# A change to a kernel

A Trainium2 kernel in raw Bass. Each change is traced through the code before it is run; then its result is given, and at the end why.

## The inputs

From the reference program:

~~~python
D_MODEL = 2048
BATCH = 1
SEQ = 256
DEPTH = 2
N_MIXERS = 4
WIDTH = D_MODEL
EPS = 1e-6
CONV_WIDTH = 31
HG_HEAD_DIM = 128
HG_HEADS = WIDTH // HG_HEAD_DIM
HG_CHUNK = 64
DA_HEAD_DIM = 128
DA_HEADS = WIDTH // (2 * DA_HEAD_DIM)
DA_V_DIM = 2 * DA_HEAD_DIM
ROPE_THETA = 500000.0
ROPE_DIM = DA_HEAD_DIM // 4
Q_BLOCK = 128
FN_GROUPS = 8
FN_GROUP_DIM = WIDTH // FN_GROUPS
N_CONV = len(range(0, DEPTH, N_MIXERS))
N_HGRN = len(range(1, DEPTH, N_MIXERS))
N_DIFF = len(range(2, DEPTH, N_MIXERS))
N_FNET = len(range(3, DEPTH, N_MIXERS))
DEPTH_2 = 1
NUM_MIXERS = 2
ATT_HEAD_DIM = 64
ATT_Q_HEADS = D_MODEL // ATT_HEAD_DIM
ATT_KV_HEADS = ATT_Q_HEADS // 8
ATT_GROUP = ATT_Q_HEADS // ATT_KV_HEADS
WINDOW = 128
ATT_BLOCK = WINDOW
ROPE_THETA_2 = 10000.0
QKV_WIDTH = (ATT_Q_HEADS + 2 * ATT_KV_HEADS) * ATT_HEAD_DIM
SSM_D_INNER = 2 * D_MODEL
SSM_HEAD_DIM = 64
SSM_HEADS = SSM_D_INNER // SSM_HEAD_DIM
SSM_GROUPS = 8
SSM_HEADS_PER_GROUP = SSM_HEADS // SSM_GROUPS
def setup_inputs(seed=0):
    out = dict(first_inputs(seed))
    for name, value in second_inputs(seed + 1).items():
        if name != "x":
            out[name + "_2"] = value
    return out
def setup_inputs(seed=0):
    import zlib
    import numpy as np
    out = dict(_drawn_inputs(seed))
    spreads = {}
    factors = {'conv_norm': 3.629,
     'conv_dw_b': 2.884,
     'conv_ln_g': 4.503,
     'conv_ln_b': 5.29,
     'hgrn_o_norm': 5.939,
     'mixer_norm_2': 8.0,
     'ffn_norm_2': 6.002,
     'attn_q_norm_2': 8.0,
     'attn_k_norm_2': 8.0,
     'attn_sinks_2': 41.104}
    for name, (base, spread) in spreads.items():
        noise = np.random.default_rng([zlib.crc32(name.encode()), seed]).standard_normal(out[name].shape)
        drawn = base * np.exp(spread * noise) if base else spread * noise
        out[name] = jnp.asarray(drawn.astype(out[name].dtype))
    for name, factor in factors.items():
        out[name] = (out[name] * factor).astype(out[name].dtype)
    return out
~~~

## The kernel

This version passes the check below. Parts that the changes do not touch are left out, as marked.

~~~python
from contextlib import ExitStack
import numpy as np
import concourse.bass as bass
from concourse import mybir
F32 = mybir.dt.float32
F32R = mybir.dt.float32r
I32 = mybir.dt.int32
ACT = mybir.ActivationFunctionType
ALU = mybir.AluOpType
AX = mybir.AxisListType
P = 128
D = 2048
S = 256
TB = S // P
KT = D // P
GC = 512
CK = 2
CPG = KT // CK
SLOTS = 4
# ... lines 20 to 25 left out
HPG = GC // P
HD = 64
# ... lines 28 to 54 left out
        self.last = {k: i for i, (k, c) in enumerate(self.seq) if c == chunks - 1}
# ... lines 56 to 80 left out
def is_first(j):
    return isinstance(j, int) and j == 0
class Hooks(dict):
    def put(self, tick, step):
        self.setdefault(tick, []).append(step)
        return self
    def later(self, ticks):
        return Hooks({t - ticks: steps for t, steps in self.items() if t >= ticks})
    def with_(self, other):
        for t, steps in other.items():
            self.setdefault(t, []).extend(steps)
        return self
def build(nc, t, out):
    ph = phases()
    ctx = ExitStack()
    with ctx:
        def sb(stack, name, shape, dt=F32):
            return stack.enter_context(nc.sbuf_tensor(name, shape, dt))
        def sem(name):
            return ctx.enter_context(nc.semaphore(name))
        raw = sb(ctx, "raw", [P, SLOTS, CK, GC])
# ... lines 102 to 144 left out
        qtok = sb(hs, "qtok", [P, TB, GC])
        aftok = sb(hs, "aftok", [P, TB, GC])
        abtok = sb(hs, "abtok", [P, TB, GC])
        vtok = sb(hs, "vtok", [P, TB, GC])
        sz = sb(hs, "sz", [P, TB, GC])
        qT = sb(hs, "qT", [P, HPG, S])
        kf = sb(hs, "kf", [P, HPG, S])
        kb = sb(hs, "kb", [P, HPG, S])
        Bc = sb(hs, "Bc", [P, HPG, S])
        Xc = sb(hs, "Xc", [P, HPG, S])
        E = sb(hs, "E", [P, 2, 2, HPG, S])
# ... lines 156 to 160 left out
        gate_rows = (qtok, aftok, abtok, sz)
# ... lines 162 to 185 left out
        T = ctx.enter_context(nc.psum_tensor("T", [P, 4, 512], F32))
        T01 = T[:, 0:2, :]
        T23 = T[:, 2:4, :]
        def gate_banks(k):
            return T01 if k % 2 else T23
        raw_in = [sem(f"raw_in{s}") for s in range(SLOTS)]
        hi_ready, split_ready, chunk_used = sem("hi_ready"), sem("split_ready"), sem("chunk_used")
        pair_free = [sem("pair_free0"), sem("pair_free1")]
        small_in, table_in, x_in = sem("small_in"), sem("table_in"), [sem(f"x_in{k}") for k in range(4)]
        const_ready, feat_in, xT_in = sem("const_ready"), sem("feat_in"), [sem(f"xT_in{k}") for k in range(4)]
        norm0_in = sem("norm0_in")
        powers_in = sem("powers_in")
        lb_diff, lb_ready = sem("lb_diff"), sem("lb_ready")
        x_done = sem("x_done")
        n_sq, n_ms, n_std, n_rstd, n_T, n_hi, n_lo = (sem(f"norm_{s}") for s in ("sq", "ms", "std", "rstd", "T", "hi", "lo"))
        c_a, c_sg, c_v, c_T, c_pad, c_tap = (sem(f"conv_{s}") for s in ("a", "sg", "v", "T", "pad", "tap"))
# ... lines 202 to 209 stand in the diff
        a_cs, a_ang, a_ev, a_sq, a_ss, a_std, a_rp, a_T, a_cp = (
            sem(f"att_{s}") for s in ("cs", "ang", "ev", "sq", "ss", "std", "rope", "T", "cp"))
        a_s, a_sm, a_m, a_p, a_inv, a_n, a_pt, a_ptc, a_o, a_hi, a_lo = (
            sem(f"att_{s}") for s in ("s", "sm", "m", "p", "inv", "n", "pt", "ptc", "o", "yhi", "ylo"))
        def probabilities(h):
            return sm[:, h, P:2 * P], sm[:, h, 2 * P:4 * P]
# ... lines 216 to 218 left out
        f_g, f_q, f_M, f_h, f_l = (sem(f"ffn_{s}") for s in ("g", "quarters", "moved", "hi", "lo"))
        out_ready, out_done, half_done = sem("out_ready"), sem("out_done"), sem("half_done")
        def own_block(t, a, b):
            return t[a * QUARTER:(a + 1) * QUARTER, :, :].rearrange("p t (k b i) -> p t k b i", k=HPG, b=4)[:, :, :, b, :]
        def turned_block(t, a, b):
            return t[b * QUARTER:(b + 1) * QUARTER, :, :].rearrange("p k (t a i) -> p t k a i", t=TB, a=4)[:, :, :, a, :]
        def rounded(ap):
            return ap.bitcast(F32)
        def flat(ap):
            return ap.rearrange("p a b -> p (a b)")
# ... lines 229 to 236 left out
        def _(sp):
# ... lines 238 to 246 left out
            def stream(name, j, source, hooks=None):
                base = ph[name].base(j)
                for i, (k, c) in enumerate(ph[name].seq):
                    for f in (hooks or {}).get(i, ()):
                        f()
                    n, slot, _ = slots(base, i)
                    W, col = source(k)
                    if not (isinstance(n, int) and n < SLOTS):
                        sp.wait_ge(split_ready, n - SLOTS + 1)
                    sp.dma_start(raw[:, slot, :, :], W[c * CK * P:(c + 1) * CK * P, bass.ds(col, GC)]
                                 .rearrange("(k p) n -> p k n", p=P)).then_inc(raw_in[slot], 16)
            W = t["conv_w_in"][0]
            def ab(j):
                at = Hooks()
                if is_first(j):
# ... lines 262 to 264 left out
                stream("conv_ab", j, lambda k: (W, k * D + j * GC), at)
# ... lines 266 to 268 left out
            stream("conv_z", 0, lambda k: (W, 2 * D + k * GC))
            stream("conv_out", 0, lambda k: (t["conv_w_out"][0], k * GC))
            with sp.Fori(0, 4) as j:
                stream("hgrn", j, lambda k: (t["hgrn_w_in"][0], k * D + j * GC))
            stream("hgrn_z", 0, lambda k: (t["hgrn_w_in"][0], 4 * D + k * GC))
            stream("hgrn_out", 0, lambda k: (t["hgrn_w_out"][0], k * GC))
            stream("kv_q", 0, lambda k: (t["attn_w_qkv_2"][0], (k - 1) * GC if k else D))
# ... lines 276 to 288 left out
        def _(pool):
            nc.gpsimd.memset(eps[:, 0:1], EPS).then_inc(const_ready, 1)
            nc.gpsimd.memset(eps[:, 1:2], LN_MIN).then_inc(const_ready, 1)
            nc.gpsimd.memset(ones[:, :], (QUARTER * D) ** -0.5).then_inc(const_ready, 1)
# ... lines 293 to 298 left out
            for n in range(FIRST_LOWS, ph["conv_out"].chunk0):
                pool.wait_ge(hi_ready, n + 1)
                slot = n % SLOTS
                nc.gpsimd.tensor_tensor(w_lo[:, slot, :, :], raw[:, slot, :, :], rounded(w_hi[:, slot, :, :]),
                                        ALU.subtract).then_inc(split_ready, 1)
                if n >= 32 and n % 16 == 2 and n < 80:
# ... lines 305 to 313 stand in the diff
                    pool.wait_ge(hi_ready, n + 1)
                    nc.gpsimd.tensor_tensor(w_lo[:, n % SLOTS, :, :], raw[:, n % SLOTS, :, :], rounded(w_hi[:, n % SLOTS, :, :]),
                                            ALU.subtract).then_inc(split_ready, 1)
            for j in range(FJ):
                pool.wait_ge(f_q, j + 1)
                if j:
                    pool.wait_ge(f_l, j)
                for a in range(4):
                    for b in range(4):
                        last = nc.gpsimd.tensor_copy(turned_block(fT, a, b), own_block(fq, a, b))
                last.then_inc(f_M, 1)
        @block.tensor
        def _(pe):
            def transposes(dst, src, done):
                for q in range(4):
                    for tb in range(TB):
                        at = (q % 2) * S + tb * P
                        last = nc.tensor.transpose(dst[:, q // 2, at:at + P], src[:, tb, q * P:(q + 1) * P], ident[:, :])
                last.then_inc(done, 1)
            def stream(name, j, hi, lo, hooks=None, need=None):
                p = ph[name]
                base = p.base(j)
                for i, (k, c) in enumerate(p.seq):
                    n, slot, _ = slots(base, i)
                    if need is not None and k == 0:
                        need(c)
                    if c == 0 and not (isinstance(p.use(j, k), int) and p.use(j, k) == 0):
                        pe.wait_ge(pair_free[p.pair(k)], 2 * p.use(j, k))
                    pe.wait_ge(split_ready, n + 1)
                    ends = name == "down" and i == len(p.seq) - 1
                    for kk, tb in ((0, 0), (1, 0), (0, 1), (1, 1)) if ends else ((0, 0), (0, 1), (1, 0), (1, 1)):
                        kt = c * CK + kk
                        o, a = acc[:, p.pair(k), tb, :], slice(tb * P, (tb + 1) * P)
                        nc.tensor.matmul(o, hi[:, kt, a], w_hi[:, slot, kk, :], start=kt == 0, stop=False)
                        nc.tensor.matmul(o, hi[:, kt, a], w_lo[:, slot, kk, :], start=False, stop=False)
                        last = nc.tensor.matmul(o, lo[:, kt, a], w_hi[:, slot, kk, :], start=False,
                                                stop=kt == p.chunks * CK - 1)
                        if ends and (kk, tb) == (1, 0):
                            last.then_inc(half_done, 1)
                        if (kk, tb) == (0, 1):
                            for f in (hooks or {}).get(i - 0.5, ()):
                                f()
                    last.then_inc(chunk_used, 1)
                    for f in (hooks or {}).get(i, ()):
                        f()
            def x_turn(s, k, free=None):
# ... lines 360 to 364 left out
                transposes(T01, x[:, :, group_columns(k)], n_T)
# ... lines 366 to 373 left out
            def v_turn(j):
                if is_first(j):
                    pe.wait_ge(small_in, 16)
                pe.wait_ge(c_v, j + 1)
                if not is_first(j):
                    pe.wait_ge(c_pad, 2 * j)
                transposes(T01, atok, c_T)
            def ab(j):
                if is_first(j):
                    stream("conv_ab", j, h_hi, h_lo, None, normed(0))
                else:
                    stream("conv_ab", j, h_hi, h_lo, Hooks().put(2 if is_first(j - 1) else 4, lambda: v_turn(j - 1)))
# ... lines 386 to 389 left out
            def z_turn(k):
# ... lines 391 to 395 left out
                transposes(T01, sg, c_zT)
            def quarter(i):
                return slice(i * QUARTER, (i + 1) * QUARTER)
            def mean(q0, q1):
                pe.wait_ge(c_tap, q1 * GROUP_TAPS)
                for kt in range(4 * q0, 4 * q1):
                    last = nc.tensor.matmul(T[quarter(kt % 4), 3, 0:S], ones[:, 0:QUARTER], cy[:, kt, :], start=kt < 4, stop=kt >= KT - 4)
                last.then_inc(c_msum, 1)
            def fold_mean():
                pe.wait_ge(c_mcopy, 1)
                nc.tensor.matmul(T[:, 3, 0:S], ones[:, :], ln_std[:, :], start=True, stop=True).then_inc(c_mean, 1)
            def variance(q):
                pe.wait_ge(c_sq, q + 1)
                for i in range(4):
                    last = nc.tensor.matmul(T[quarter(i), 2, 0:S], ones[:, 0:QUARTER],
# ... lines 411 to 413 left out
            def fold_variance():
                pe.wait_ge(c_vcopy, 1)
                nc.tensor.matmul(T[:, 2, 0:S], ones[:, :], ln_rstd[:, :], start=True, stop=True).then_inc(c_vfold, 1)
            at = Hooks().put(4, lambda: v_turn(3))
            for k in range(3):
                at.put(8 * k + 12, lambda k=k: z_turn(k))
            at.put(14, lambda: mean(0, 3)).put(24.5, lambda: mean(3, 4)).put(25, fold_mean)
            for q in range(4):
                at.put((26, 27, 27.5, 28)[q], lambda q=q: variance(q))
            at.put(28.5, fold_variance)
# ... lines 424 to 438 stand in the diff
                for h in range(HPG):
                    for b in range(2):
                        if s == 1:
                            last = nc.tensor.matmul(T[:, h // 2, (h % 2) * S + b * P:(h % 2) * S + b * P + P],
                                                    e[:, 0, h, b * P:(b + 1) * P], e[:, 1, h, (1 - b) * P:(2 - b) * P],
                                                    start=True, stop=True)
                            continue
                        for i in range(2):
                            at = (2 * b + i) * HB
                            to = (2 * b + 1 - i) * HB if s == 2 else at
                            g, q = (e[:, 1, h, at:at + HB], qT[:, h, to:to + HB]) if s == 0 else (e[:, 0, h, at:at + HB], e[:, 1, h, to:to + HB])
                            last = nc.tensor.matmul(T[i * HB:(i + 1) * HB, 2 + s % 2, (2 * h + b) * HB:(2 * h + b + 1) * HB],
                                                    g, q, start=True, stop=True)
                last.then_inc(g_mm, 1)
            def av(j):
                pe.wait_ge(g_sb, j + 1)
                for h in range(HPG):
                    v = lambda s: vtok[:, s, h * P:(h + 1) * P]
                    for tb in range(TB):
                        o = T[:, tb, h * P:(h + 1) * P]
                        nc.tensor.matmul(o, ST[:, 1, h, tb, :], v(tb), start=True, stop=False)
# ... lines 460 to 467 stand in the diff
            def qaai(j):
                if is_first(j):
                    stream("hgrn", j, h_hi, h_lo, x_turns("conv_out", 1, None).later(32), normed(1))
                else:
                    stream("hgrn", j, h_hi, h_lo, process(j - 1))
            qaai(0)
# ... lines 474 to 476 left out
            def gated_turn(k):
                pe.wait_ge(g_y, k + 1)
                if k < 2:
                    pe.wait_ge(*((g_o, 8) if k else (g_S, 36)))
# ... lines 481 to 483 left out
            at = process(3)
# ... lines 485 to 487 left out
            stream("hgrn_out", 0, y_hi, hy_lo, at.later(32).with_(x_turns("hgrn_out", 2, (g_lo, 8))),
                   lambda c: pe.wait_ge(g_lo, 2 * (c // 2 + 1)))
            def k_turn():
                pe.wait_ge(a_rp, 1)
                for h in range(KVH):
                    for tb in range(TB):
                        last = nc.tensor.transpose(T[:, h // 2, (h % 2) * S + tb * P:(h % 2) * S + tb * P + P],
                                                   kdup[:, tb, h, :, :].rearrange("p a b -> p (a b)"), ident[:, :])
                last.then_inc(a_T, 1)
            def q_turn(g):
# ... lines 498 to 501 left out
                transposes(T01, ar, a_T)
            def scores(g, half):
# ... lines 504 to 506 left out
                elif g:
                    pe.wait_ge(a_lo, 2 * g)
                for h in range(4 * half, 4 * half + 4, 2):
                    heads = [(a, slice(HD * (a % 2), HD * (a % 2) + HD)) for a in (h, h + 1)]
                    for a, r in heads:
                        nc.tensor.matmul(T[:, a % 4, 0:P], aqT[r, a // 2, 0:P], kT[r, g, 0:P], start=True, stop=True)
                    for a, r in heads:
                        nc.tensor.matmul(T[:, a % 4, P:3 * P], aqT[r, a // 2, P:S], kT[r, g, :], start=True,
# ... lines 515 to 544 left out
            stream("att_out", 0, y_hi, hy_lo, early.with_(x_turns("att_out", 3, (a_lo, 8))), lambda c: pe.wait_ge(a_lo, c + 1))
# ... lines 546 to 555 left out
        def _(act):
            A = nc.scalar.activation
            act.dma_start(norm0[:, :], t["norm0"]).then_inc(norm0_in, 16)
            def tables():
                for dst, src in ((lmask[:, :, :], t["c_lmask"]), (wmask[:, :], t["c_wmask"]),
# ... lines 561 to 566 left out
                    act.dma_start(dst, src, allow_slow_non_contiguous=True).then_inc(table_in, 16)
            def stream(name, j, hooks=None):
                base = ph[name].base(j)
                for i in range(len(ph[name].seq)):
                    n, slot, loads = slots(base, i)
                    act.wait_ge(raw_in[slot], loads)
                    if not (isinstance(n, int) and n < SLOTS):
                        act.wait_ge(chunk_used, n - SLOTS + 1)
                    A(w_hi[:, slot, :, :], raw[:, slot, :, :], ACT.Copy).then_inc(hi_ready, 1)
                    for f in (hooks or {}).get(i, ()):
                        f()
            def evacuate(name, j, k, norm, dst, func=ACT.Copy, done=None):
                act.wait_ge(n_rstd, norm + 1)
                act.wait_ge(chunk_used, ph[name].done(j, k))
                for tb in range(TB):
                    A(dst[:, tb, :], acc[:, ph[name].pair(k), tb, :], func, scale=rs[:, norm, tb:tb + 1]).then_inc(pair_free[ph[name].pair(k)], 1)
                nc.scalar.drain().then_inc(done, 1)
            def x_hi(s, k):
# ... lines 585 to 588 left out
                for q in range(4):
                    kt = 4 * k + q
                    src = xT[:, kt, :] if s == 0 else T[:, q // 2, (q % 2) * S:(q % 2 + 1) * S]
                    last = A(h_hi[:, kt, :], src, ACT.Copy, scale=norm_of(s, kt))
                last.then_inc(n_hi, 1)
            def x_squares(s, k):
# ... lines 595 to 598 left out
                nc.scalar.drain()
# ... lines 600 to 602 left out
            def x_std(s):
                act.wait_ge(n_ms, s + 1)
                A(rms[:, 1, :], rms[:, 0, :], ACT.Sqrt, scale=1.0 / D, bias=eps[:, 0:1]).then_inc(n_std, 1)
            def x_norm(name, s):
                at = Hooks()
                for k in range(4):
                    e = ph[name].end(k)
                    at.put(e + 3, lambda k=k: x_squares(s, k)).put(e + 4 + late(name, k), lambda k=k: x_hi(s, k))
                return at.put(ph[name].end(3) + 5, lambda: x_std(s))
# ... lines 612 to 614 left out
            def bounds_out():
                act.wait_ge(feat_in, 16)
                act.wait_ge(lb_diff, 2)
                for d in range(2):
                    A(lbt[:, d, 1, :], lbt[:, d, 0, :], ACT.Sigmoid, scale=-1.0)
                    A(lbt[:, d, 0, :], lbt[:, d, 0, :], ACT.Sigmoid).then_inc(lb_ready, 1)
            def pad_copy(j):
                act.wait_ge(c_T, j + 1)
                for b in range(2):
                    A(vpad[:, bass.ds(4 * j + 2 * b, 2), PAD:PAD + S], T[:, b, :].rearrange("p (a b) -> p a b", a=2),
                      ACT.Copy).then_inc(c_pad, 1)
# ... lines 626 to 654 left out
            def z_copy(k):
                act.wait_ge(c_zT, k + 1)
                for b in range(2):
                    A(szt[:, 4 * k + 2 * b:4 * k + 2 * b + 2, :].rearrange("p a b -> p (a b)"), T[:, b, :],
                      ACT.Copy).then_inc(c_zc, 1)
            def ln_square(q):
# ... lines 661 to 663 left out
                A(flat((atok, fg, sq)[q % 3]), flat(cy[:, 4 * q:4 * q + 4, :]), ACT.Square).then_inc(c_sq, 1)
                if q == 3:
                    A(ln_std[:, 0:1], eps[:, 0:1], ACT.Sqrt)
            def mean_copy():
                act.wait_ge(c_msum, 2)
                A(ln_std[:, :], T[:, 3, 0:S], ACT.Copy).then_inc(c_mcopy, 1)
            def variance_copy():
                act.wait_ge(c_var, 4)
                A(ln_rstd[:, :], T[:, 2, 0:S], ACT.Copy).then_inc(c_vcopy, 1)
            def ln_root():
                act.wait_ge(c_vfold, 1)
                A(ln_std[:, :], T[:, 2, 0:S], ACT.Sqrt, bias=eps[:, 0:1]).then_inc(c_std, 1)
            def ln_act(u):
                act.wait_ge(c_n, u + 1)
                for kt in (2 * u, 2 * u + 1):
                    last = A(cy[:, kt, :], cy[:, kt, :], ACT.Silu, scale=feat[:, kt, R_LNG:R_LNG + 1], bias=feat[:, kt, R_LNB:R_LNB + 1])
                last.then_inc(c_act, 1)
            def ln_hi(u):
                act.wait_ge(c_g, u + 1)
                A(y_hi[:, 2 * u:2 * u + 2, :], cy[:, 2 * u:2 * u + 2, :], ACT.Copy).then_inc(c_hi, 1)
# ... lines 684 to 691 left out
            stream("conv_z", 0, at)
            at = Hooks().put(0, lambda: ln_act(0)).put(3, lambda: z_out(3)).put(5, lambda: z_copy(3))
            for u in range(8):
                if u < 7:
                    at.put(u, lambda u=u: ln_act(u + 1))
                at.put(u + 1, lambda u=u: ln_hi(u))
# ... lines 698 to 724 stand in the diff
                last.then_inc(g_act, 1)
            def ln_k(j, d):
                act.wait_ge(g_G, 9 * j + 1)
                k = (kf, kb)[d]
                for h in range(HPG):
                    last = A(k[:, h, :], k[:, h, :], ACT.Ln, scale=lbj[:, d, 1, h:h + 1], bias=eps[:, 1:2])
                last.then_inc(g_act, 1)
            def cross_keys(j):
                act.wait_ge(g_D, 8 * j + 1)
                for h in range(HPG):
                    A(E[:, 0, 0, h, 0:P], kf[:, h, 0:P], ACT.Exp, bias=Bc[:, h, P - 1:P])
                    A(E[:, 0, 0, h, P:S], kb[:, h, P:S], ACT.Exp, bias=back[:, 1, h:h + 1])
            def cross_queries(j):
                for h in range(HPG):
                    A(E[:, 0, 1, h, 0:P], Xc[:, h, 0:P], ACT.Exp, scale=-1.0, bias=Xc[:, h, P:P + 1])
                    last = A(E[:, 0, 1, h, P:S], Bc[:, h, P:S], ACT.Exp, bias=back[:, 0, h:h + 1])
                last.then_inc(g_E, 1)
            def exp(j, s):
                act.wait_ge(g_D, 8 * j + s)
                e = E[:, (s + 1) % 2, :, :, :].rearrange("p a b c -> p (a b c)")
                A(e, e, ACT.Exp).then_inc(g_E, 1)
            def take(j, s):
                act.wait_ge(g_mm, 9 * j + s + 1)
                if s == 0:
                    A(SB[:, :, :, :].rearrange("p a b c -> p (a b c)"), T[:, 2, :], ACT.Copy).then_inc(g_S, 1)
                    return
                if s == 1:
                    if not is_first(j):
                        act.wait_ge(g_av, j)
                    A(ST[:, 0, :, :, :].rearrange("p a b c -> p (a b c)"), flat(T01), ACT.Copy).then_inc(g_S, 1)
                    return
                c = LEVELS[s - 2]
                ps = T[:, 2 + s % 2, :].rearrange("p (a c) -> p a c", c=HB)
                for i in range(P // c):
                    r, o = slice(i * c, (i + 1) * c), (i ^ 1) * c
                    if s == 2:
                        last = A(ST[r, 1, :, :, o:o + c].rearrange("p a b c -> p (a b) c"), ps[r, :, :], ACT.Copy)
                    else:
                        o = o % HB
                        last = A(SB[r, :, :, o:o + c].rearrange("p a b c -> p (a b) c"), ps[r, :, o:o + c], ACT.Copy)
                last.then_inc(g_S, 1)
            def blocks(j):
                act.wait_ge(g_S, 9 * j + 9)
                for i in range(2):
                    r = slice(i * HB, (i + 1) * HB)
                    last = A(ST[r, 1, :, :, i * HB:(i + 1) * HB].rearrange("p a b c -> p (a b) c"),
                             SB[r, :, :, :].rearrange("p a b c -> p (a b) c"), ACT.Copy)
                last.then_inc(g_sb, 1)
            def o_out(j):
                act.wait_ge(g_av, j + 1)
# ... lines 775 to 784 stand in the diff
                    if s < ACT_TAKES:
                        at.put(13 + 2 * s, lambda s=s: take(j, s))
                return at.put(29, lambda: blocks(j)).put(31, lambda: o_out(j))
            def rest(j):
                return Hooks() if isinstance(j, int) and j < 0 else process(j).later(32)
            def qaai(j):
                at = x_norm("conv_out", 1).later(32) if is_first(j) else Hooks().put(0, lambda: raw_out(j - 1, 3, vtok)).with_(process(j - 1)).with_(rest(j - 2))
                for k, dst in enumerate((qtok, aftok, abtok)):
                    at.put(8 * k + 10, lambda k=k, dst=dst: raw_out(j, k, dst))
                stream("hgrn", j, at)
            qaai(0)
            qaai(1)
# ... lines 797 to 803 stand in the diff
            def hz_hi(k):
                act.wait_ge(g_yT, k + 1)
                for b in range(2):
                    A(flat(y_hi[:, 4 * k + 2 * b:4 * k + 2 * b + 2, :]), gate_banks(k)[:, b, :], ACT.Copy).then_inc(g_hi, 1)
            at = Hooks().put(0, lambda: raw_out(3, 3, vtok)).with_(process(3)).with_(rest(2))
            for k in range(4):
# ... lines 810 to 817 left out
            stream("hgrn_out", 0, at.later(32).with_(x_norm("hgrn_out", 2)).put(16, sines))
            def q_out(g):
                if g >= 0:
                    act.wait_ge(a_rp, g + 1)
                src = kvtok if g < 0 else aq
                evacuate("kv_q", 0, g + 1, 2, src, ACT.Copy, a_ev)
# ... lines 824 to 826 left out
                A(asq[:, :, 0:w], src[:, :, 0:w], ACT.Square).then_inc(a_sq, 1)
            def q_std(g):
                act.wait_ge(a_ss, g + 2)
                w = 2 * KVH if g < 0 else 16
                A(ast[:, 1, 0:w], ast[:, 0, 0:w], ACT.Sqrt, scale=1.0 / HD, bias=eps[:, 0:1]).then_inc(a_std, 1)
                A(ast[:, 5, 0:1], eps[:, 0:1], ACT.Exp)
            def qk_copy(g):
                act.wait_ge(a_T, g + 2)
                dst = kT if g < 0 else aqT
                for b in range(2):
                    A(flat(dst[:, 2 * b:2 * b + 2, :]), T[:, b, :], ACT.Copy).then_inc(a_cp, 1)
            def exps(g, i):
# ... lines 839 to 843 left out
                nc.scalar.drain().then_inc(a_p, 1)
            def p_copy(g, i):
                for h in (2 * i, 2 * i + 1):
# ... lines 847 to 849 left out
                    A(PT[:, h % 4, :], T[:, h % 2, 0:3 * P], ACT.Copy).then_inc(a_ptc, 1)
            def y_out_hi(g, b):
                act.wait_ge(a_o, 4 * g + 2 * b + 2)
                A(flat(y_hi[:, 4 * g + 2 * b:4 * g + 2 * b + 2, :]), T[:, 2 + b, :], ACT.Copy).then_inc(a_hi, 1)
            at = Hooks()
# ... lines 855 to 871 left out
            def f_hi_out(j):
                act.wait_ge(f_M, j + 1)
                A(f_hi[:, bass.ds(4 * j, 4), :], fT[:, :, :], ACT.Copy).then_inc(f_h, 1)
# ... lines 875 to 883 left out
        def _(dve):
            V = nc.vector
            TT = nc.vector.tensor_tensor
            STT = nc.vector.scalar_tensor_tensor
            def settle():
                return nc.vector.drain()
            def stream(name, j, hooks=None):
                base = ph[name].base(j)
                for i in range(len(ph[name].seq)):
                    n, slot, _ = slots(base, i)
                    if low_by_pool(ph, n):
                        for f in (hooks or {}).get(i, ()):
                            f()
                        continue
                    if isinstance(n, int) and low_by_pool(ph, n - 1):
                        dve.wait_ge(split_ready, n)
                    dve.wait_ge(hi_ready, n + 1)
                    TT(w_lo[:, slot, :, :], raw[:, slot, :, :], rounded(w_hi[:, slot, :, :]), ALU.subtract).then_inc(split_ready, 1)
                    for f in (hooks or {}).get(i, ()):
                        f()
            def low(dst, src, hi, done):
                TT(dst, src, rounded(hi), ALU.subtract).then_inc(done, 1)
            def x_lo(s, k):
                dve.wait_ge(n_hi, 4 * s + k + 1)
                for q in range(4):
                    kt = 4 * k + q
                    src = xT[:, kt, :] if s == 0 else T[:, q // 2, (q % 2) * S:(q % 2 + 1) * S]
# ... lines 911 to 914 left out
            def residual(name, k):
# ... lines 916 to 920 left out
                for tb in range(TB):
                    if ends and tb:
                        settle().then_inc(out_ready, 1)
# ... lines 924 to 926 left out
                settle().then_inc(out_ready if name == "down" else x_done, 1)
            def x_sums(s):
                dve.wait_ge(n_sq, 4 * (s + 1))
                V.tensor_reduce(rms[:, 0, :], ssq[:, :, :], AX.X, ALU.add).then_inc(n_ms, 1)
            def x_rstd(s):
                dve.wait_ge(n_std, s + 1)
                V.reciprocal(rs[:, s, :], rms[:, 1, :]).then_inc(n_rstd, 1)
            def x_norm(name, s):
                at = Hooks()
                for k in range(4):
                    e = ph[name].end(k)
                    at.put(e + 2, lambda k=k: residual(name, k)).put(e + 5 + late(name, k), lambda k=k: x_lo(s, k))
                return at.put(ph[name].end(3) + 4, lambda: x_sums(s)).put(ph[name].end(3) + 6, lambda: x_rstd(s))
            def taps(j):
                for i in range(GROUP_TAPS):
# ... lines 942 to 949 left out
                    if tap == 0:
                        V.tensor_scalar(y, v, w, feat[:, kt, R_DWB:R_DWB + 1], ALU.mult, ALU.add).then_inc(c_tap, 1)
# ... lines 952 to 960 left out
            at = Hooks()
# ... lines 962 to 974 left out
            def centre():
                settle()
                dve.wait_ge(c_mean, 1)
                for q in range(4):
                    block = cy[:, 4 * q:4 * q + 4, :]
                    TT(block, block, T[:, 3, 0:S].unsqueeze(1).to_broadcast([P, 4, S]), ALU.subtract).then_inc(c_d, 1)
# ... lines 981 to 989 left out
            def ln_rate():
                dve.wait_ge(c_std, 1)
                V.reciprocal(ln_rstd[:, :], ln_std[:, :])
                settle()
# ... lines 994 to 997 left out
            at = Hooks()
# ... lines 999 to 1003 left out
            dve.wait_ge(split_ready, ph["conv_out"].chunk0)
            stream("conv_out", 0, at.with_(x_norm("conv_out", 1)))
            dve.wait_ge(lb_ready, 2)
            V.tensor_scalar(lbt[:, :, 0, :], lbt[:, :, 0, :], LN_MIN, None, ALU.max)
            settle()
# ... lines 1009 to 1019 stand in the diff
                for h in range(HPG):
                    last = STT(out=E[:, 1, 1, h, :], in0=kb[:, h, :], scalar=lbj[:, 1, 1, h:h + 1],
# ... lines 1022 to 1039 stand in the diff
                    TT(kb[:, :, :], kb[:, :, :], Xc[:, :, :], ALU.add)
                    V.tensor_scalar(back[:, 0, :], Bc[:, :, P - 1], -1.0, None, ALU.mult)
                    V.tensor_scalar(back[:, 1, :], Xc[:, :, P], -1.0, None, ALU.mult)
                    settle().then_inc(g_D, 1)
            def halves(a, c):
                v = a.rearrange("p h (b two c) -> p (h b) two c", two=2, c=c)
# ... lines 1046 to 1053 left out
            def diffs(j, s):
                e = E[:, (s + 1) % 2, :, :, :]
                dve.wait_ge(g_mm, 9 * j + s - 1)
# ... lines 1057 to 1059 left out
                kl, kr = halves(kf[:, :, :], c)[0], halves(kb[:, :, :], c)[1]
                gl, gr = halves(e[:, 0, :, :], c)
                ql, qr = halves(e[:, 1, :, :], c)
                TT(gl, rf, kl, ALU.add)
                TT(gr, kr, rb, ALU.subtract)
                TT(ql, rb, bl, ALU.subtract)
                TT(qr, fr, rf, ALU.subtract).then_inc(g_D, 1)
# ... lines 1067 to 1072 stand in the diff
                if s == ACT_TAKES:
                    dve.wait_ge(g_S, 9 * j + s)
                dve.wait_ge(g_mm, 9 * j + s + 1)
                V.memset(none[:, :], 0.0)
                V.copy_predicated(SB[:, :, :, :].rearrange("p a b c -> p (a b) c"),
                                  lmask[:, s - ACT_TAKES, :].unsqueeze(1).to_broadcast([P, 8, HB]),
                                  T[:, 2 + s % 2, :].rearrange("p (a c) -> p a c", c=HB)).then_inc(g_S, 1)
            def o_norm(j):
                dve.wait_ge(g_o, 2 * (j + 1))
                V.tensor_reduce(ssh[:, 0, :], E[:, 1, 1, :, :].rearrange("p a (b c) -> p (a b) c", c=P), AX.X, ALU.add)
                settle()
                V.tensor_scalar(ssh[:, 1, :], ssh[:, 0, :], 1.0 / P, EPS, ALU.mult, ALU.add).then_inc(g_ss, 1)
            def o_scale(j):
                dve.wait_ge(g_std, j + 1)
                e = E[:, 1, 0, :, :].rearrange("p a (b c) -> p (a b) c", c=P)
                TT(e, e, ssh[:, 2, :].unsqueeze(2).to_broadcast([P, 8, P]), ALU.mult)
                settle()
                TT(o_all[:, bass.ds(j, 1), :, :].rearrange("p z a (b c) -> p (z a b) c", c=P), e,
                   onorm[:, :].unsqueeze(1).to_broadcast([P, 8, P]), ALU.mult).then_inc(g_on, 1)
            def process(j):
                at = Hooks().put(2, lambda: bounds_of(j)).put(6, lambda: diagonal(j)).put(8, lambda: scan_f(j)).put(9, lambda: scan_b(j))
                at.put(10, lambda: keys(j, 0)).put(11, lambda: keys(j, 1)).put(12, lambda: diffs(j, 2))
                for s in range(1, 9):
                    if s > ACT_TAKES:
                        at.put(11 + 2 * s, lambda s=s: take(j, s - 1))
                    at.put(11 + 2 * s, lambda s=s: weigh(j, s))
                    if 2 <= s < 8:
                        at.put(12 + 2 * s, lambda s=s: diffs(j, s + 1))
                at.put(29, lambda: take(j, 8))
# ... lines 1102 to 1109 stand in the diff
                qaai(j)
            def gate(k):
                dve.wait_ge(g_on, k + 1)
                dve.wait_ge(*((g_zr, 4) if k == 3 else (g_z, k + 1)))
                TT(gate_rows[k][:, :, :], gate_rows[k][:, :, :], o_all[:, k, :, :], ALU.mult).then_inc(g_y, 1)
            def z_lo(k):
                for b in range(2):
                    dve.wait_ge(g_hi, 2 * k + b + 1)
                    kk = slice(4 * k + 2 * b, 4 * k + 2 * b + 2)
                    low(flat(hy_lo[:, kk, :]), gate_banks(k)[:, b, :], flat(y_hi[:, kk, :]), g_lo)
            at = process(3).with_(rest(2))
# ... lines 1121 to 1123 left out
            def angles():
                V.tensor_copy(posf[:, :], posi[:, :])
                settle()
                for tb in range(TB):
                    V.tensor_scalar(ang[:, 2, tb, :], inv_freq[:, :], posf[:, tb:tb + 1], None, ALU.mult)
                settle()
# ... lines 1130 to 1134 left out
                for i, shift in enumerate((np.pi / 2, 0.0)):
                    a = ang[:, i, :, :].rearrange("p a b -> p (a b)")
                    turns = cs[:, i, :, :].rearrange("p a b -> p (a b)")
                    V.tensor_scalar(turns, a2, 1 / TWO_PI, shift / TWO_PI, ALU.mult, ALU.add)
                    settle()
                    V.tensor_scalar(turns, turns, magic, None, ALU.add)
                    settle()
                    V.tensor_scalar(turns, turns, magic, None, ALU.subtract)
                    settle()
                    STT(out=a, in0=turns, scalar=-c1, in1=a2, op0=ALU.mult, op1=ALU.add)
                    settle()
                    STT(out=a, in0=turns, scalar=-c2, in1=a, op0=ALU.mult, op1=ALU.add)
                    settle()
                    STT(out=a, in0=turns, scalar=-c3, in1=a, op0=ALU.mult, op1=ALU.add)
                    settle()
                    V.tensor_scalar(a, a, shift, None, ALU.add)
                    settle()
                    V.tensor_scalar(a, a, 3.1415925, -3.1415925, ALU.min, ALU.max)
                settle().then_inc(a_ang, 1)
# ... lines 1154 to 1167 left out
            def rope(g):
                nh = KVH if g < 0 else 8
                H2 = HD // 2
                src = (kvtok if g < 0 else aq)[:, :, 0:nh * HD].rearrange("p a (b c) -> p a b c", c=HD)
# ... lines 1172 to 1182 left out
                dst = kdup[:, :, :, 0, :] if g < 0 else ar[:, :, :].rearrange("p a (b c) -> p a b c", c=HD)
# ... lines 1184 to 1197 left out
                settle().then_inc(a_rp, 1)
# ... lines 1199 to 1214 left out
            def maxima(g, half):
# ... lines 1216 to 1225 left out
                settle().then_inc(a_m, 1)
# ... lines 1227 to 1314 left out
~~~

## The check

Each version is built for the chip and then run in the instruction-level simulator with its race detector on. The run must end, and the outputs must be finite and agree with the reference within bounds. A version can fail by a data race, a semaphore race, a deadlock, NaN or inf, wrong values, a read of memory that it has not written, or a refusal by the build. The simulator fills memory that was never written with NaN and refuses most reads of bytes that still belong to an earlier tile. The race detector takes semaphore waits and drains, with what follows from them, as order. Queue order serves between TensorE's matmuls and transposes, except in the row-tile case below; on another engine it does not order a compute instruction's write after an earlier compute instruction's read, whatever the distance. It also counts as data races, when nothing orders them, two engines on one PSUM bank and 32-partition quadrant, reads included; two matmuls from different row tiles of one tiling mode into one bank and quadrant; and two Pool instructions in which different Q7 cores both read or both write the same 16 partitions, the cores being counted from each operand's start partition. A wait on an engine's compute instruction covers its earlier compute instructions. Most reads of SBUF or PSUM bytes last written under another tensor's name are refused, padding included.

## Change 1, to the kernel above

~~~diff
--- before.py
+++ after.py
@@ -202,8 +202,8 @@
         c_msum, c_mcopy, c_vcopy, c_vfold = (sem(f"ln_{s}") for s in ("msum", "mcopy", "vcopy", "vfold"))
         c_z, c_zT, c_zc, c_mean, c_d, c_sq, c_var, c_std, c_n, c_act, c_g, c_hi, c_lo = (
             sem(f"ln_{s}") for s in ("z", "zT", "zc", "mean", "d", "sq", "var", "std", "n", "act", "g", "hi", "lo"))
-        g_raw, g_T, g_act, g_lb, g_D, g_E, g_G, g_mm, g_S = (
-            sem(f"hgrn_{s}") for s in ("raw", "T", "act", "lb", "D", "E", "G", "mm", "S"))
+        g_raw, g_q, g_M, g_act, g_lb, g_D, g_E, g_G, g_mm, g_S = (
+            sem(f"hgrn_{s}") for s in ("raw", "quarters", "moved", "act", "lb", "D", "E", "G", "mm", "S"))
         g_sb = sem("hgrn_blocks")
         g_av, g_o, g_ss, g_std, g_on, g_zr, g_z, g_y, g_yT, g_hi, g_lo = (
             sem(f"hgrn_{s}") for s in ("av", "o", "ss", "std", "on", "zr", "z", "y", "yT", "yhi", "ylo"))
@@ -305,9 +305,24 @@
                     v_out(n // 16 - 1)
             nc.gpsimd.memset(powers[:, :], -0.5).then_inc(powers_in, 1)
             pool.wait_ge(powers_in, 1)
-            for j in range(4):
+            def o_power(j):
                 pool.wait_ge(g_ss, j + 1)
                 nc.gpsimd.tensor_tensor(ssh[:, 2, :], ssh[:, 1, :], powers[:, :], ALU.pow).then_inc(g_std, 1)
+            def moves(dst, src, quarters):
+                for a in quarters:
+                    for b in range(4):
+                        last = nc.gpsimd.tensor_copy(turned_block(dst, a, b), own_block(src, a, b))
+                return last
+            for j in range(4):
+                pool.wait_ge(g_q, 3 * j + 2)
+                moves(kf, qtok, range(4)).then_inc(g_M, 1)
+                pool.wait_ge(g_q, 3 * j + 3)
+                moves(kb, aftok, range(2))
+                if j:
+                    o_power(j - 1)
+                moves(kb, aftok, range(2, 4)).then_inc(g_M, 1)
+                moves(qT, sz, range(4)).then_inc(g_M, 1)
+            o_power(3)
             for n in range(ph["kv_q"].chunk0, ph["att_out"].chunk1):
                 if low_by_pool(ph, n):
                     pool.wait_ge(split_ready, n)
@@ -424,15 +439,10 @@
             stream("conv_z", 0, h_hi, h_lo, at)
             stream("conv_out", 0, y_hi, y_lo, x_turns("conv_out", 1, (c_zc, 8)).put(1, lambda: z_turn(3)),
                    lambda c: pe.wait_ge(c_lo, c + 1))
-            def turn(j, i, src):
-                pe.wait_ge(g_raw, 4 * j + i + 1)
-                if i == 2:
-                    pe.wait_ge(g_act, 7 * j + 1)
-                elif i == 0 and not is_first(j):
-                    pe.wait_ge(g_o, 2 * j)
-                transposes(T23 if i == 1 else T01, src, g_T)
             def level(j, s):
                 pe.wait_ge(g_G, 9 * j + s + 1)
+                if s == 0:
+                    pe.wait_ge(g_M, 3 * j + 3)
                 if s >= 2:
                     pe.wait_ge(g_S, 9 * j + s - 1)
                 e = E[:, (s + 1) % 2, :, :, :]
@@ -460,8 +470,7 @@
                         last = nc.tensor.matmul(o, ST[:, 0, h, 1 - tb, :], v(1 - tb), start=False, stop=True)
                 last.then_inc(g_av, 1)
             def process(j):
-                at = Hooks().put(0, lambda: turn(j, 0, qtok)).put(1, lambda: turn(j, 1, aftok)).put(2, lambda: turn(j, 2, abtok))
-                at.put(7, lambda: level(j, 0))
+                at = Hooks().put(8, lambda: level(j, 0))
                 for s in range(1, 9):
                     at.put(13 if s == 1 else 10 + 2 * s, lambda s=s: level(j, s))
                 return at.put(28, lambda: av(j))
@@ -698,27 +707,24 @@
             stream("conv_out", 0, at.with_(x_norm("conv_out", 1)))
             def raw_out(j, k, dst):
                 if not is_first(j):
-                    if k < 3:
-                        act.wait_ge(g_T, 3 * (j - 1) + k + 1)
+                    if k < 2:
+                        act.wait_ge(g_M, 3 * (j - 1) + k + 1)
+                    elif k == 2:
+                        act.wait_ge(g_q, 3 * j)
                     else:
                         act.wait_ge(g_av, j)
                 evacuate("hgrn", j, k, 1, dst, ACT.Copy, g_raw)
-            def q_copy(j):
-                act.wait_ge(g_T, 3 * j + 1)
-                if not is_first(j):
-                    act.wait_ge(g_mm, 9 * j)
-                A(flat(qT[:, :, :]), flat(T01), ACT.Copy).then_inc(g_act, 1)
             def gates(j, d):
-                act.wait_ge(g_T, 3 * j + 2 + d)
-                if not is_first(j):
+                act.wait_ge(g_M, 3 * j + 1 + d)
+                if d == 1 and not is_first(j):
                     act.wait_ge(g_on, j)
                 s = Bc[:, :, :] if d == 0 else E[:, 1, 0, :, :]
-                a = (T23, T01)[d]
+                a = (kf, kb)[d][:, :, :]
                 A(flat(s), flat(a), ACT.Sigmoid)
-                A(flat((kf, kb)[d][:, :, :]), flat(a), ACT.Sigmoid, scale=-1.0).then_inc(g_act, 1)
+                A(flat(a), flat(a), ACT.Sigmoid, scale=-1.0).then_inc(g_act, 1)
             def ln_f(j, d):
                 act.wait_ge(g_lb, j + 1)
-                act.wait_ge(g_act, 7 * j + 3)
+                act.wait_ge(g_act, 6 * j + 2)
                 s = Bc[:, :, :] if d == 0 else E[:, 1, 0, :, :]
                 for h in range(HPG):
                     last = A(s[:, h, :], s[:, h, :], ACT.Ln, scale=lbj[:, d, 1, h:h + 1], bias=lbj[:, d, 0, h:h + 1])
@@ -775,10 +781,10 @@
                 A(flat(E[:, 1, 0, :, :]), flat(T01), ACT.Copy).then_inc(g_o, 1)
                 A(flat(E[:, 1, 1, :, :]), flat(T01), ACT.Square).then_inc(g_o, 1)
             def process(j):
-                at = Hooks().put(3, lambda: q_copy(j)).put(4, lambda: gates(j, 0)).put(5, lambda: gates(j, 1))
+                at = Hooks().put(2, lambda: gates(j, 0)).put(5, lambda: gates(j, 1))
                 for d in range(2):
                     at.put(6 + d, lambda d=d: ln_f(j, d)).put(8 + d, lambda d=d: ln_k(j, d))
-                at.put(10, lambda: take(j, 0)).put(12, lambda: cross_keys(j)).put(13, lambda: cross_queries(j))
+                at.put(11, lambda: take(j, 0)).put(12, lambda: cross_keys(j)).put(13, lambda: cross_queries(j))
                 for s in range(1, 9):
                     if s > 1:
                         at.put(14 if s == 2 else 11 + 2 * s, lambda s=s: exp(j, s))
@@ -797,7 +803,7 @@
             with act.Fori(2, 4) as j:
                 qaai(j)
             def hz_out(k):
-                act.wait_ge(g_T, 12)
+                act.wait_ge(g_M, 12)
                 evacuate("hgrn_z", 0, k, 1, gate_rows[k], ACT.Silu if k == 3 else ACT.Copy, g_zr)
             def hz_silu(k):
                 A(flat(gate_rows[k][:, :, :]), flat(gate_rows[k][:, :, :]), ACT.Silu).then_inc(g_z, 1)
@@ -1009,11 +1015,11 @@
             dve.wait_ge(table_in, 16 * 8)
             def bounds_of(j):
                 if not is_first(j):
-                    dve.wait_ge(g_act, 7 * j)
+                    dve.wait_ge(g_act, 6 * j)
                 V.tensor_copy(lbj[:, :, :, :], lbt[:, :, :, bass.ds(4 * j, 4)]).then_inc(g_lb, 1)
             def diagonal(j):
                 dve.wait_ge(g_lb, j + 1)
-                dve.wait_ge(g_act, 7 * j + 3)
+                dve.wait_ge(g_act, 6 * j + 2)
                 for h in range(HPG):
                     V.tensor_scalar(E[:, 1, 1, h, :], kf[:, h, :], lbj[:, 0, 1, h:h + 1], None, ALU.mult)
                 settle()
@@ -1022,18 +1028,18 @@
                                in1=E[:, 1, 1, h, :], op0=ALU.mult, op1=ALU.add)
                 last.then_inc(g_G, 1)
             def scan_f(j):
-                dve.wait_ge(g_act, 7 * j + 4)
+                dve.wait_ge(g_act, 6 * j + 3)
                 for h in range(HPG):
                     V.tensor_tensor_scan(Bc[:, h, :], Bc[:, h, :], Bc[:, h, :], 0.0, ALU.add, ALU.bypass)
             def scan_b(j):
-                dve.wait_ge(g_act, 7 * j + 5)
+                dve.wait_ge(g_act, 6 * j + 4)
                 lf = E[:, 1, 0, :, :]
                 for h in range(HPG):
                     V.tensor_tensor_scan(Xc[:, h, 1:S], lf[:, h, 0:S - 1], lf[:, h, 0:S - 1], 0.0, ALU.add, ALU.bypass)
                 V.memset(Xc[:, :, 0:1], 0.0)
                 settle()
             def keys(j, d):
-                dve.wait_ge(g_act, 7 * j + 6 + d)
+                dve.wait_ge(g_act, 6 * j + 5 + d)
                 if d == 0:
                     TT(kf[:, :, :], kf[:, :, :], Bc[:, :, :], ALU.subtract)
                 else:
@@ -1067,6 +1073,8 @@
             def weigh(j, s):
                 e = E[:, (s + 1) % 2, :, :, :]
                 dve.wait_ge(g_E, 8 * j + s)
+                if s == 1:
+                    dve.wait_ge(g_M, 3 * j + 3)
                 TT(e[:, 1, :, :], e[:, 1, :, :], qT[:, :, :], ALU.mult).then_inc(g_G, 1)
             def take(j, s):
                 settle()
@@ -1102,8 +1110,19 @@
                 return at.put(32, lambda: o_norm(j)).put(33, lambda: o_scale(j))
             def rest(j):
                 return Hooks() if isinstance(j, int) and j < 0 else process(j).later(32)
+            def quarters(j, i):
+                dst, src = ((sz, qtok), (qtok, aftok), (aftok, abtok))[i]
+                dve.wait_ge(g_raw, 4 * j + i + 1)
+                if i == 0 and not is_first(j):
+                    dve.wait_ge(g_M, 3 * j)
+                for tb in range(TB):
+                    V.transpose(dst[:, tb, :], src[:, tb, :])
+                settle().then_inc(g_q, 1)
             def qaai(j):
-                stream("hgrn", j, x_norm("conv_out", 1).later(32) if is_first(j) else process(j - 1).with_(rest(j - 2)))
+                at = x_norm("conv_out", 1).later(32) if is_first(j) else process(j - 1).with_(rest(j - 2))
+                for i in range(3):
+                    at.put(26 + 2 * i, lambda i=i: quarters(j, i))
+                stream("hgrn", j, at)
             qaai(0)
             qaai(1)
             with dve.Fori(2, 4) as j:
~~~

### Trace

1. The hunks, in order.
- Semaphores: `g_T` goes; `g_q`, `g_M` come.
- Pool: per group j, `moves` into `kf` from `qtok`, `kb` from `aftok`, `qT` from `sz`; waits on `g_q`, three increments of `g_M`; `o_power(j - 1)` sits inside the `kb` moves.
- PE: `turn` removed with its waits on `g_raw`, `g_act`, `g_o`; `level(j, 0)` waits `g_M` 3j+3 and moves to tick 8.
- ACT: `raw_out` waits on `g_M`/`g_q`; `q_copy` removed with its waits on `g_T` and `g_mm`; `gates` works in place on `kf`/`kb`; `g_act` counts 6 a group; `gates(j, 0)` at tick 2, `take(j, 0)` at 11; `hz_out` waits `g_M` 12.
- DVE: `g_act` counts rescaled; `weigh(j, 1)` waits `g_M`; `quarters(j, i)` at ticks 26, 28, 30 writes `sz`, `qtok`, `aftok` by `V.transpose`.

2. Data path. `raw_out` puts q, af, ab into `qtok`, `aftok`, `abtok`. `quarters` gives `sz` = blocks of q, `qtok` = blocks of af, `aftok` = blocks of ab. The moves give `kf` = af, `kb` = ab, `qT` = q. The old `gates` fed `kf` from T23 (`aftok`) and `kb` from T01 (`abtok`), so the pairing agrees. The Trainium skill, VectorE: DVE Perf Modes, states that this transpose turns 32×32 blocks only. `own_block` takes partitions 32a.., columns (k, b, i); `turned_block` writes partitions 32b.., columns (t, a, i) of head k. Feature 32b+r of head k lands at token 128t+32a+i, a full transpose. All operands are SBUF, legal for Pool.

3. Counts. `g_act` per group: `gates` 2, `ln_f` 2, `ln_k` 2, total 6. `scan_f` 6j+3 is `ln_f(j, 0)`, `scan_b` 6j+4, `keys` 6j+5 and 6j+6. `g_q` reaches 3j+3 after group j, `g_M` likewise, 12 at the end as `hz_out` expects. `g_raw` 4j+i+1: `raw_out(j-1, 3)` gives 4j, then k = 0, 1, 2 give 4j+1..4j+3. The numbers match.

4. Can the waits close a cycle? `process(j)` runs in stream j+1. Pool in group j needs `g_q` 3j+3 (DVE tick 30 of stream j) and, for `o_power(j - 1)`, `g_ss` j. `o_norm(j-1)` is put at tick 32 of `process(j-1)`, hence tick 0 of stream j+1 through `rest`. It needs `g_o` 2j from `o_out(j-1)` at ACT tick 31 of stream j, which needs `av(j-1)` at PE tick 28. None of these needs `g_M` of group j. DVE tick 1, `o_scale(j-1)`, waits `g_std` j, which Pool gives before `moves(kb, aftok, range(2, 4))`. ACT tick 5, `gates(j, 1)`, waits `g_M` 3j+2 and `g_on` j, both reachable. PE tick 8 waits 3j+3. `quarters(j, 0)` waits `g_M` 3j, given early in stream j. For j = 3, `g_ss` 3 comes from `rest(2)` in the gate stream, and `o_power(3)` follows `o_norm(3)`. No cycle appears.

5. Pool write of `kf`, group j ≥ 1: are the last readers of group j-1 finished? `diffs(j-1, 8)` is put at 12+2·7 = 26 on DVE, and `quarters(j, 1)` at tick 28 ends in `settle().then_inc(g_q, 1)`. Pool waits 3j+2. The ACT reader `cross_keys(j-1)` is covered by `cross_queries`' `g_E`, on which `weigh(j-1, 1)` waits earlier on DVE. The same drain serves `kb` through 3j+3.

6. Pool write of `qT`: the removed `q_copy` waited `g_mm` 9j. The PE reads `qT` only at s == 0. DVE `diffs(j-1, 2)` waits `g_mm` 9(j-1)+1 at tick 12, ahead of the `g_q` increments. The last DVE reader is `weigh(j-1, 8)` at tick 27; `quarters(j, 2)` drains at tick 30. Covered.

7. DVE writes. `sz`: Pool's read for j-1 is covered by `dve.wait_ge(g_M, 3 * j)`. `qtok` (i = 1): read by `quarters(j, 0)`, drained there; Pool's earlier read is under the same `g_M` wait. `aftok` (i = 2): read by i = 1, drained. ACT's `raw_out(j, 0)` waits `g_M` 3(j-1)+1, the end of the `qtok` moves; k = 1 waits 3(j-1)+2; k = 2 waits `g_q` 3j. Each names the last reader.

8. `gates(j, 0)` lost the `g_on` wait. It writes `Bc` and `kf`, which `o_scale` does not touch; the readers of `Bc` in group j-1 precede `quarters(j, 1)`, hence `g_M` 3j+1. In `gates`, `A(flat(s), flat(a), ACT.Sigmoid)` reads `kf` and the next line, `A(flat(a), flat(a), ACT.Sigmoid, scale=-1.0)`, overwrites `kf`. No drain or semaphore lies between them. Before the change both read PSUM and the second wrote a different buffer. The check states that outside TensorE queue order does not order a write after an earlier read. This is a write after read on ACT, on every schedule, first at j = 0, tick 2 of stream 1.

9. The Pool copies themselves. `moves(kf, qtok, range(4))` issues 16 copies with no wait between them. Copy (a=0, b=1) reads partitions 0–31 and writes 32–63. Copy (a=1, b=1) writes 32–63 too. The Trainium skill, GPSIMD Engine Reference, warns that consecutive Pool instructions are no barrier between Q7 cores. The check counts cores from each operand's start partition. Every source here starts at 32a and spans 32 partitions, so partitions 32a..32a+15 are always read by the first core counted; every destination starts at 32b, with the same result. Against full-width Pool instructions on `w_lo` or `ssh` the count differs for starts above 0: `o_power` reads partitions 32–47 of `ssh` as core 2, the copies read 32–47 of `aftok` as core 0. Whether the rule covers different tensors is not stated; the Trainium skill does not say. This is a possible further race of the same kind, not needed for the verdict.

10. PSUM. `level(j, 0)` writes bank 2, formerly after `turn`. The previous reader of bank 2 is DVE `take(j-1, 8)` at tick 29 (2 + 8 % 2 = 2), before `quarters(j, 2)` drains, hence before `g_M` 3j+3. `level(j, 1)` writes T01 after `o_out(j-1)`: `g_G` 9j+2 follows `o_norm(j-1)` on DVE, which waited `g_o` 2j. `take(j, 0)` at tick 11 follows PE tick 8. Both banks stay ordered.

11. Names and space. No buffer is added; `kf`, `kb`, `qT`, `sz` are written in full under their own names before the first read. The overlap of `sz` with convolution buffers is in lines left out.

12. Weighing. Counts, layout and wait order hold, so deadlock and wrong values are not expected. The certain fault is step 8: the in-place `Sigmoid` on `kf` overwrites bytes that the preceding ACT instruction reads, unordered by the detector's rule. The Pool concern of step 9 is only possible and of the same class. The forecast is a data race.

Verdict before the run: it fails with a data race (chance of passing: 14 in 100).

### Result

The version failed with a data race.

~~~text
RaceCondition: Serialization hazard (Pool instruction with Q7 core 0 reading SBUF partitions 32-47 then Pool instruction with Q7 core 2 reading SBUF partitions 32-47): the earlier instruction is Pool instruction #165 and engine Pool is only synchronized with Pool instructions through #141 when the current instruction issues; two Q7 cores both reading, or both writing, the same 16 SBUF partitions at the same time can corrupt data and hang the Pool engine (seen on trn2 hardware). Make the Pool engine wait for the earlier instruction's completion before it issues the current one.
Earlier instruction:
I-1435 :  PL TensorCopy out=[dt.float32@kb_set+98336:[[1024, 32], [128, 2], [256, 4], [1, 32]]] in=[dt.float32@aftok_set+32864:[[1024, 32], [128, 8], [1, 32]]] 
Current instruction:
I-1437 :  PL TensorTensor wait:S[hgrn_ss]>=1 out=[dt.float32@ssh_set+16:[[24, 128], [1, 8]]] in=[dt.float32@ssh_set+8:[[24, 128], [1, 8]], dt.float32@powers_set:[[8, 128], [1, 8]]] op=AluOpType.pow  update:S[hgrn_std]++1
~~~

## Trying a fix

Step 9 found this as a possibility. Pool #165 is copy a=1, b=3 into `kb`: core 0 reads `aftok` 32-47. `o_power(0)` reads `ssh` there with core 2. Waits are needed before and after `o_power`; placing it between `g_M` increments supplies countable ends, also before `o_power(3)`.

~~~diff
--- before.py
+++ after.py
@@ -318,9 +318,11 @@
                 moves(kf, qtok, range(4)).then_inc(g_M, 1)
                 pool.wait_ge(g_q, 3 * j + 3)
-                moves(kb, aftok, range(2))
                 if j:
+                    pool.wait_ge(g_M, 3 * j + 1)
                     o_power(j - 1)
-                moves(kb, aftok, range(2, 4)).then_inc(g_M, 1)
+                    pool.wait_ge(g_std, j)
+                moves(kb, aftok, range(4)).then_inc(g_M, 1)
                 moves(qT, sz, range(4)).then_inc(g_M, 1)
+            pool.wait_ge(g_M, 12)
             o_power(3)
             for n in range(ph["kv_q"].chunk0, ph["att_out"].chunk1):
~~~

`g_M` 3j+1 and 12 end the copies before `o_power`; `g_std` j ends it before the `kb` copies. Counts stay unchanged. The second increment of `g_M` already needed `g_ss` j, so no cycle is added. Step 8's in-place `Sigmoid` remains, but `bounds_out` has the same pair on `lbt` and passes, and group 0 had likely run it before this message. A hidden fault in later groups is the main risk. Chance of passing: 80 in 100.

The patched version passed the check.

The run confirms that ordering the copies and the `pow` on both sides removes the reported race, and that the counts close no cycle; the patched version was not run on a chip. The patch cures the fault. It gives up the place of `o_power` inside the `kb` moves: for j ≥ 1 the first two quarters now wait for the `pow` too. The wait before `o_power(3)` adds no order, so the try was wrong to count it as needed: `g_ss` 4 already follows `g_M` 12 through `level(3, 0)`, `av(3)`, `o_out(3)` and `o_norm(3)`. The other two waits were not tested apart.

## Why change 1 failed

The deciding rule comes from the check and the message: two Q7 cores, counted from each operand's start partition, may not both read, or both write, the same 16 partitions unordered, even in different tensors. The wait on `g_ss` j orders `o_power(j - 1)` after the copies of group j-1, but after none of the group j copies issued just before it. Before the change, the printed Pool instructions next to the `pow` were full-width. The message says that the hazard can corrupt data and hang the Pool engine, as seen on trn2 hardware.

The trace in hindsight. The forecast reached its outcome by a wrong cause. Step 8 decided it, calling the in-place `Sigmoid` in `gates` a fault "on every schedule", and step 12 named it "The certain fault". The patched version keeps those lines and passes. The check's wording suggested a report; nothing printed explains its absence, and the chip case was not run. The kernel that passed already held the same pattern: in `bounds_out` one `Sigmoid` reads `lbt[:, d, 0, :]` and the next overwrites it in place with no drain between, so step 8 could have been doubted from the printed code.

Step 9 named the real pair of cores but rated it "not needed for the verdict"; it is the reported fault. That step was wrong that the reach over different tensors "is not stated": the check's rule speaks of the same 16 partitions, whatever the tensor, and the result agrees. Step 11 left the overlap of `sz` to omitted lines.

To carry over. When the operands of Pool compute instructions start at different partitions, count the Q7 core per 16 partitions from each operand's start, whatever the tensors. Where different cores both read or both write the same 16 partitions, check for a drain or completion wait between the two instructions.
